# A change to a kernel

A Trainium2 kernel in Tile for eight cores. Each change is traced through the code before it is run; then its result is given, and at the end why.

## The inputs

From the reference program:

~~~python
D_MODEL = 1024
BATCH = 1
SEQ = 1024
DEPTH = 1
CTX_LEN = 256
GRID_W = 64
RG_WIDTH = D_MODEL
RG_HEADS = 8
RG_HEAD_DIM = RG_WIDTH // RG_HEADS
RG_C = 8.0
CONV_WIDTH = 4
CONV_PAD_LO = 1
S5_WIDTH = D_MODEL
S5_GROUP = 16
S5_GROUPS = S5_WIDTH // S5_GROUP
S5_STATE = 64
DT_MIN = 1e-3
DT_MAX = 1e-1
MIX_WIDTH = RG_WIDTH + S5_WIDTH
IN_WIDTH = 2 * RG_WIDTH + S5_WIDTH
D_FF = 4 * D_MODEL
N_MOD = 6
DEEPNORM_ALPHA = (2.0 * DEPTH) ** 0.25
DEEPNORM_BETA = (8.0 * DEPTH) ** -0.25
LN_EPS = 1e-5
kernel_name = 'hybrid_rglru_s5_deepnorm_prefix_dit'
~~~

## The kernel

This version passes the check below. Parts that the changes do not touch are left out, as marked.

~~~python
import math
import numpy as np
import ml_dtypes
from concourse import mybir
import concourse.bass as bass
from concourse.libnrt import PhysicalAddress, logical_to_physical_core_id, get_dma_mask_from_physical
BF = mybir.dt.bfloat16
F32 = mybir.dt.float32
ACT = mybir.ActivationFunctionType
ALU = mybir.AluOpType
DEP = mybir.DependencyInfo(mybir.DependencyClass.Sync, mybir.DependencyReason.DATA)
ORD = mybir.DependencyInfo(mybir.DependencyClass.NoSync, mybir.DependencyReason.DATA)
G8 = [list(range(8))]
ALPHA = 2.0 ** 0.25
EPS = 1e-5
MAGIC = 1.5 * 2.0 ** 23
TWO_PI = 2.0 * math.pi
SIN_SCALE = TWO_PI * (1.0 - 3e-7)
CORES = ("core_a", "core_b", "hbm")
def input_shard_spec():
    s4 = (None, None, CORES, None)
    s5 = (None, None, CORES, None, None)
# ... lines 23 to 44 left out
class Peer:
    def __init__(self, src, dst):
        self.to = dict(pid=dst.pnc, routing_id=dst.rid, dma_engine_mask=get_dma_mask_from_physical(src.phys, dst.phys))
        self.inc = bin(self.to["dma_engine_mask"]).count("1")
def rank_pa(arm, rank):
    phys = logical_to_physical_core_id(arm.logical - arm.logical % 8 + rank, arm.node_id_4)
    return PhysicalAddress.from_phys(phys % 128, node_id=arm.node_id_4)
def constants():
    q = np.arange(8)
    expo = np.zeros((128, 33), np.float32)
    for par in range(2):
        expo[:64, par * 8:par * 8 + 8] = 15 - 2 * q - par
        expo[64:, par * 8:par * 8 + 8] = 2 * q + par
        expo[:64, 16 + par * 8:24 + par * 8] = 2 * q + 1 + par
        expo[64:, 16 + par * 8:24 + par * 8] = 16 - 2 * q - par
    cidx = np.broadcast_to(np.arange(80, dtype=np.float32), (128, 80))
    m16 = (np.arange(128)[:, None] % 16 == np.arange(16)[None, :]).astype(np.float32)
    return np.ascontiguousarray(np.concatenate([expo, cidx, m16], axis=1))
def kernel(tc, ins, outs):
    nc = tc.nc
    V, S, T, P, SP = nc.vector, nc.scalar, nc.tensor, nc.gpsimd, nc.sync
    pid = nc.partition_id()
    class Stream:
        def __init__(self, eng):
            self.eng, self.last, self.bb = eng, None, None
        def behind(self, ins):
            if self.last is not None and self.bb is nc.cur_bb:
                tc.add_manual_dep(ins, self.last.name, ORD, reason="order")
            self.last, self.bb = ins, nc.cur_bb
        def __getattr__(self, name):
            fn = getattr(self.eng, name)
            def call(*a, **k):
                r = fn(*a, **k)
                self.behind(r.ins)
                return r
            return call
    V, S, T, P, SP = (Stream(e) for e in (V, S, T, P, SP))
    def tt(out, a, b, op, eng=V):
        return eng.tensor_tensor(out, a, b, op)
    def ts(out, a, s1, op0, s2=None, op1=None, eng=V):
        if op1 is None:
            return eng.tensor_scalar(out, a, s1, None, op0)
        return eng.tensor_scalar(out, a, s1, s2, op0, op1)
    def after(later, earlier):
        tc.add_manual_dep(later.ins, earlier.ins.name, DEP, reason="pace")
        return later
    with tc.sbuf_pool(name="sb", bufs=1) as pool, tc.psum_pool(name="ps", bufs=8) as psp, \
            tc.tile_pool(name="dr", bufs=1, space=bass.MemoryType.DRAM) as dp:
        glu = pool.tile([128, 8, 1024], BF, name="glu")
        wo = pool.tile([128, 8, 1024], BF, name="wo")
        xtA = pool.tile([128, 8, 64], BF, name="xtA")
        xtB = pool.tile([128, 8, 64], BF, name="xtB")
        gT = pool.tile([128, 8, 128], BF, name="gT")
        rT = pool.tile([128, 8, 128], BF, name="rT")
        front = tc.sbuf_pool(name="front", bufs=1)
        fp = front.__enter__()
        def psum(shape, dt=F32):
            t = psp.tile(shape, dt, tag="ps", name="ps")
            return t
        def r8(ap):
            return ap.rearrange("(k p) -> k p", p=128)
        def ft(shape, name, dt=BF, tag=None):
            return fp.tile(shape, dt, name=name, tag=tag or name)
        vv = ft([128, 2, 8, 16, 16], "vv", tag="C")
        ada1 = ft([128, 8, 256], "ada1", tag="ada")
        pxv = ft([128, 2, 8, 16, 16], "pxv", tag="A")
        tmpa = ft([128, 8, 17, 16], "tmpa", tag="B")
        wsel = ft([128, 8, 240], "wsel", tag="wsel")
        xq = ft([128, 1024], "xq", tag="xq")
        cq = ft([32, 1024], "cq")
        xallA = ft([128, 8, 8, 64], "xallA")
        xallB = ft([128, 8, 8, 64], "xallB")
        xallC = ft([128, 8, 8, 32], "xallC")
        win = ft([128, 8, 3, 128], "win")
        winl = ft([128, 8, 3, 128], "winl")
        m1a = ft([128, 8, 4], "m1a", F32)
        m2a = pool.tile([128, 8, 4], F32, name="m2a")
        c1cm = tc.collective(replica_groups=G8, shared_outs=[t[:] for t in (xallA, xallB, xallC, m1a, rT, gT, m2a)], sems=7)
        c1 = c1cm.__enter__()
        def send(slot, tile, out, in_, **how):
            inc = c1.remote_dma_broadcast_einops(out, in_, remote_sem=c1.sems[slot], **how)
            c1.wait_inc(c1.sems[slot], inc, acquire=[tile[:]])
            P.last, P.bb = c1.last_trigger.ins, nc.cur_bb
            return c1.last_trigger
        def gather(slot, tile, out, in_):
            return send(slot, tile, out, in_, repeat="R p f -> S p R f")
        ident = pool.tile([128, 128], BF, name="ident")
        rowc = ft([16, 128], "rowc")
        rowa = ft([48, 128], "rowa")
        rows = ft([12, 128], "rows")
        prm = ft([8, 3, 2, 64], "prm")
        ldt = ft([8, 2], "ldt")
        cst = ft([128, 129], "cst", F32)
        expo, cidx, m16 = cst[:, 0:33], cst[:, 33:113], cst[:, 113:129]
        bb = ft([128, 2, 8, 16], "bb")
        cc = ft([128, 2, 2, 64], "cc")
        wg = ft([128, 4, 128], "wg")
        ada = ins["ada_w"][0].rearrange("(k p) c -> p k c", p=128)
        wv = ins["w_in"][0].rearrange("(k p) (s c) -> p k s c", p=128, s=3)
        SP.dma_start(out=xq[:], in_=ins["x"][0])
        S.dma_start(out=ident[:], in_=nc.inline_tensor(np.eye(128, dtype=ml_dtypes.bfloat16), name="eye_tab")[:, :])
        S.dma_start(out=rowc[0:8, :], in_=r8(ins["c"][0]))
        S.dma_start(out=rowc[8:16, :], in_=r8(ins["c_ctx"]))
        P.dma_start(out=ldt[:], in_=ins["s5_log_dt"][0].rearrange("d g -> g d"))
        P.dma_start(out=prm[:, 1], in_=ins["s5_a_im"][0].rearrange("d g p -> g d p"))
        P.dma_start(out=prm[:, 0], in_=ins["s5_a_re"][0].rearrange("d g p -> g d p"))
        P.dma_start(out=cst[:], in_=nc.inline_tensor(constants(), name="cst_tab")[:, :])
        S.dma_start(out=cq[:], in_=ins["ctx"][0])
        SP.dma_start(out=ada1[:], in_=ada[:, :, bass.ds(pid * 256, 256)])
        S.dma_start(out=rowa[:], in_=r8(ins["ada_b"][0]))
        SP.dma_start(out=win[:, :, 2, :], in_=wv[:, :, 2, bass.ds(pid * 128, 128)])
        P.dma_start(out=rows[5:7, :], in_=ins["rg_lambda"][0])
        P.dma_start(out=rows[7:9, :], in_=ins["rg_ba"][0])
        P.dma_start(out=rows[9:11, :], in_=ins["rg_bi"][0])
        P.dma_start(out=rows[0:4, :], in_=ins["conv_w"][0])
        P.dma_start(out=rows[4:5, :], in_=ins["conv_b"][:, :])
        P.dma_start(out=rows[11:12, :], in_=ins["s5_d"][:, :])
# ... lines 162 to 166 left out
        bz = ft([128, 2, 1152], "bz")
        rgx = ft([128, 1286], "rgx")
        kt_ = ft([128, 2, 16, 16], "kt_")
        halfpi = ft([128, 1], "halfpi", F32)
        ones = pool.tile([128, 128], BF, name="ones")
        epst = pool.tile([128, 1], F32, name="epst")
        one1 = pool.tile([1, 128], BF, name="one1")
# ... lines 174 to 187 left out
        ptc = psum([128, 16], BF)
        T.transpose(ptc[:], rowc[:], ident[0:16, 0:16])
        vc = ft([128, 16], "vc", F32)
        tnc = ft([128, 16], "tnc", F32)
        S.activation(tnc[:], ptc[:], ACT.Tanh, scale=0.5)
        V.tensor_copy(vc[:], ptc[:])
        S.copy(xtB[:], pxa[:, :, 64:128])
        sil = pool.tile([128, 2, 8], BF, name="sil")
        V.scalar_tensor_tensor(sil[:].rearrange("p a b -> p (a b)"), tnc[:], 1.0, vc[:], ALU.add, ALU.mult)
        V.tensor_copy(wsel[:, :, 112:128], ident[:].rearrange("p (g h) -> p g h", h=16))
        V.tensor_copy(prm[:, 2], ldt[:].unsqueeze(2).to_broadcast([8, 2, 64]))
        pp = psum([128, 3, 8], BF)
        for i in range(3):
            T.transpose(pp[:, i, :], prm[:, i].rearrange("g d p -> g (d p)"), ident[0:8, 0:8])
        pm = psum([128, 2, 2])
        for i in range(2):
            for k in range(8):
                T.matmul(pm[:, i, :], ada1[:, k, i * 128:(i + 1) * 128], sil[:, :, k], start=k == 0, stop=k == 7)
        pv = ft([128, 3, 8], "pv", F32)
        V.tensor_copy(pv[:], pp[:])
        are, aim = pv[:, 0], pv[:, 1]
        small = ft([128, 24, 8], "small", F32)
# ... lines 210 to 214 left out
        ts(Yt, Yt, 1.0 / TWO_PI, ALU.mult)
        ts(t0, Yt, MAGIC, ALU.add, MAGIC, ALU.subtract)
        tt(f1, Yt, t0, ALU.subtract)
        m1 = ft([128, 4], "m1", F32)
        ts(m1[:], pm[:].rearrange("p a b -> p (a b)"), 0.5, ALU.mult)
        gather(1, m1a, m1a[:], m1[:])
        xb_sent = gather(2, xallB, xallB[:].rearrange("p r k t -> p r (k t)"), xtB[:].rearrange("p k t -> p (k t)"))
        pxc = psum([128, 8, 32], BF)
        for k in range(8):
            T.transpose(pxc[:, k, :], cq[:, k * 128:(k + 1) * 128], ident[0:32, 0:32])
        pta = psum([128, 48], BF)
        T.transpose(pta[:], rowa[:], ident[0:48, 0:48])
        ptr_ = psum([128, 12], BF)
        T.transpose(ptr_[:], rows[:], ident[0:12, 0:12])
        pcc = psum([128, 2, 128], BF)
        for i in range(2):
            T.transpose(pcc[:, i, :], cc[:, i].rearrange("q d p -> q (d p)"), ident[:])
        xe = ft([128, 8, 33], "xe", F32)
        fe = ft([128, 8, 33], "fe", F32)
# ... lines 234 to 246 left out
        ab = pool.tile([128, 48], F32, name="ab")
# ... lines 248 to 250 left out
        S.activation(rho, X, ACT.Exp, scale=16.0)
        S.activation(th, X, ACT.Tanh, scale=0.5)
# ... lines 253 to 255 left out
        S.activation(siny, f1, ACT.Sin, scale=SIN_SCALE)
        S.activation(sy, f1, ACT.Sin, scale=SIN_SCALE / 2)
# ... lines 258 to 260 left out
        vec = pool.tile([128, 12], F32, name="vec")
        V.tensor_copy(vec[:], ptr_[:])
        def col(i):
            return vec[:, i:i + 1]
        half = ft([128, 5], "half", F32)
# ... lines 266 to 273 left out
        V.scalar_tensor_tensor(em1, th, 2.0, t0, ALU.mult, ALU.mult)
        m1f = ft([128, 2, 16], "m1f", F32)
        tt(m1f[:].rearrange("p b (r a) -> p r a b", a=2), m1a[:].rearrange("p r (a b) -> p r a b", a=2),
           ab[:, 0:16].rearrange("p (r a) -> p r a", a=2).unsqueeze(3).to_broadcast([128, 8, 2, 2]), ALU.add)
        sc1 = ft([128, 2, 8], "sc1", F32)
        ts(sc1[:], m1f[:, :, 8:16], 1.0, ALU.add)
        xtD = ft([128, 8, 32], "xtD")
        xtE = ft([128, 8, 32], "xtE", F32)
        tt(xtE[:], xtC[:], sc1[:, 1].unsqueeze(2).to_broadcast([128, 8, 32]), ALU.mult)
        tt(xtD[:], xtE[:], m1f[:, 1, 0:8].unsqueeze(2).to_broadcast([128, 8, 32]), ALU.add)
        xc_sent = gather(3, xallC, xallC[:].rearrange("p r k t -> p r (k t)"), xtD[:].rearrange("p k t -> p (k t)"))
        for k in range(8):
            ts(winl[:, k, 2], win[:, k, 2], sc1[:, 0, k:k + 1], ALU.mult)
        shb = ft([128, 8], "shb")
        V.tensor_copy(shb[:], m1f[:, 0, 0:8])
        def xrhs(k, h):
            return (xallA, xallB)[h][:, :, k, :]
        for s in (0, 1):
            after(SP.dma_start(out=win[:, :, s, :], in_=wv[:, :, s, bass.ds(pid * 128, 128)]), xc_sent)
        for d in range(2):
            SP.dma_start(out=wg[:, d], in_=ins["rg_wa"][0, d, 0])
            SP.dma_start(out=wg[:, 2 + d], in_=ins["rg_wi"][0, d, 0])
        pace = []
        def load(out, in_):
            d = SP.dma_start(out=out, in_=in_)
            after(d, pace[-4] if len(pace) >= 4 else xc_sent)
            pace.append(d)
        ada2 = ft([128, 8, 512], "ada2", tag="ada")
        for k in range(0, 8, 2):
            load(ada2[:, k:k + 2], ada[:, k:k + 2, bass.ds(pid * 512 + 2048, 512)])
        rowsb = pool.tile([72, 128], BF, name="rowsb")
        for off, n, cnt in ((0, "s5_glu_b", 8), (8, "b_out", 8), (16, "ln1_g", 8), (24, "ln1_b", 8), (32, "mlp_b2", 8), (40, "mlp_b1", 16)):
            SP.dma_start(out=rowsb[off:off + cnt, :], in_=r8(ins[n][0]))
        gv = ins["s5_glu_w"][0].rearrange("(k p) c -> p k c", p=128)
        wov = ins["w_out"][0].rearrange("(k p) c -> p k c", p=128)
        for k in range(8):
            load(glu[:, k], gv[:, k])
        for k in range(8):
            load(wo[:, k], wov[:, k])
        bias = ft([128, 3], "bias", F32)
        s5u = ft([128, 2, 8, 80], "s5u", tag="s5u")
        pb = psum([128, 3])
        pS = [psum([128, 8, 64]) for _ in range(2)]
        for k in range(8):
            T.matmul(pS[0][:], winl[:, k, 2, :], xrhs(k, 0), start=k == 0, stop=k == 7)
        for k in range(8):
            T.matmul(pb[:, 2:3], win[:, k, 2, :], shb[:, k:k + 1], start=k == 0, stop=k == 7)
        for k in range(8):
            T.matmul(pS[1][:], winl[:, k, 2, :], xrhs(k, 1), start=k == 0, stop=k == 7)
        pSc = psum([128, 256])
        for k in range(8):
            T.matmul(pSc[:], win[:, k, 2, :], xallC[:, :, k, :], start=k == 0, stop=k == 7)
        pw = ft([128, 2, 8, 33], "pw")
        tt(pw[:, 1], xe[:], sne[:], ALU.mult)
        tt(pw[:, 0], xe[:], cse[:], ALU.mult)
        V.tensor_copy(bias[:, 2:3], pb[:, 2:3])
        S.copy(pxv[:, 0], pw[:, 0, :, 0:16].unsqueeze(3).to_broadcast([128, 8, 16, 16]))
        S.activation(s5u[:, 0, :, 16:80], pS[0][:], ACT.Identity, bias=bias[:, 2:3])
        S.copy(pxv[:, 1], pw[:, 1, :, 0:16].unsqueeze(3).to_broadcast([128, 8, 16, 16]))
        tt(t0, sy, sy, ALU.mult)
        ts(cm1, t0, -2.0, ALU.mult)
        V.scalar_tensor_tensor(re, cm1, 1.0, em1, ALU.add, ALU.mult)
        V.scalar_tensor_tensor(im, em1, 1.0, siny, ALU.add, ALU.mult)
# ... lines 337 to 354 left out
        tt(bbar[:, 1], btmp[:, 2], btmp[:, 3], ALU.add)
        ts(nr[:], fr[:], MAGIC, ALU.add, MAGIC, ALU.subtract, eng=P)
        tt(fr[:], fr[:], nr[:], ALU.subtract, eng=P)
        rhoa = ft([128, 8, 80], "rhoa", F32)
        P.tensor_copy(rhoa[:], rho.unsqueeze(2).to_broadcast([128, 8, 80]))
        P.memset(rhoa[:, :, 0:1], 0.0)
        ct = ft([128, 3, 8, 16], "ct")
        S.copy(ct[:, 0].rearrange("p g h -> p (g h)"), pcc[:, 0])
        S.activation(ct[:, 1].rearrange("p g h -> p (g h)"), pcc[:, 1], ACT.Copy, scale=-1.0)
        S.activation(ct[:, 2].rearrange("p g h -> p (g h)"), pcc[:, 0], ACT.Copy, scale=-1.0)
        S.copy(s5u[:, :, :, 0:16], pSc[:].rearrange("p (c q k) -> p k q c", k=2, q=8))
        rots = ft([128, 8, 80], "rots")
        rotc = ft([128, 8, 80], "rotc")
        S.activation(rots[:], fr[:], ACT.Sin, scale=SIN_SCALE)
        S.activation(fr[:], fr[:], ACT.Abs)
        S.activation(rotc[:], fr[:], ACT.Sin, scale=-SIN_SCALE, bias=halfpi[:])
        vt = tmpa[:, :, 0:16]
        def bj(i):
            return bbar[:, i].unsqueeze(2).to_broadcast([128, 8, 16, 16])
        pj = [pxv[:, i] for i in range(2)]
        tt(vv[:, 0], pj[0], bj(0), ALU.mult)
        ts(s5u[:, 1, :, 16:80], pS[1][:], bias[:, 2:3], ALU.add)
        for k in range(8):
            ts(winl[:, k, 0], win[:, k, 0], sc1[:, 0, k:k + 1], ALU.mult)
        tt(vt, pj[1], bj(1), ALU.mult)
        tt(vv[:, 0], vv[:, 0], vt, ALU.subtract)
        tt(vv[:, 1], pj[0], bj(1), ALU.mult)
        tt(vt, pj[1], bj(0), ALU.mult)
        tt(vv[:, 1], vv[:, 1], vt, ALU.add)
        wy = ft([128, 2, 8, 17, 16], "wy")
        tmpc = ft([128, 8, 17, 16], "tmpc")
        def cj(i):
            return ct[:, i].unsqueeze(2).to_broadcast([128, 8, 17, 16])
        tt(wy[:, 1], pw[:, 0, :, 16:33].unsqueeze(3).to_broadcast([128, 8, 17, 16]), cj(1), ALU.mult, eng=P)
        tt(tmpc[:], pw[:, 1, :, 16:33].unsqueeze(3).to_broadcast([128, 8, 17, 16]), cj(2), ALU.mult, eng=P)
        tt(wy[:, 1], wy[:, 1], tmpc[:], ALU.add, eng=P)
        P.tensor_copy(bz[:].rearrange("p i (g x) -> p i g x", x=144)[:, :, :, 0:16], bbar[:])
        u5 = ft([128, 2, 8, 96], "u5")
        def u5part(kt, gq, eng):
            p = psum([128, 4, 80])
            for gi in range(4):
                for q in range(8):
                    T.matmul(p[:, gi], wsel[:, gq * 4 + gi, 112 - 16 * q:240 - 16 * q], s5u[:, kt, q, :], start=q == 0, stop=q == 7)
            (S.copy if eng is S else V.tensor_copy)(u5[:, kt, gq * 4:gq * 4 + 4, 0:80], p[:])
        u5part(0, 0, V)
        u5part(0, 1, V)
        lamn = ft([128, 2], "lamn", F32)
        s2 = ft([128, 2], "s2", F32)
        k4 = ft([128, 2], "k4", F32)
        S.activation(lamn[:], vec[:, 5:7], ACT.Softplus, scale=-1.0)
        gdum = ft([128, 1], "gdum", F32)
        S.activation(gdum[:], lamn[:, 0:1], ACT.Gelu_apprx_tanh)
        px = ft([128, 2, 8, 17, 16], "px", tag="A")
        dcw = ft([128, 4, 128], "dcw")
        for k in range(4):
            ts(dcw[:, k], ident[:], col(k), ALU.mult, 0.5, ALU.mult)
        ts(s2[:], lamn[:], -4.0, ALU.mult)
        ts(k4[:], lamn[:], 2.0, ALU.mult)
        for k in range(8):
            T.matmul(pb[:, 0:1], win[:, k, 0, :], shb[:, k:k + 1], start=k == 0, stop=k == 7)
        V.tensor_copy(bias[:, 0:1], pb[:, 0:1])
        for h in range(2):
            p = psum([128, 8, 64])
            for k in range(8):
                T.matmul(p[:], winl[:, k, 0, :], xrhs(k, h), start=k == 0, stop=k == 7)
            o = rgx[:, 260:1284].rearrange("p (r h w) -> p h r w", h=2, w=64)[:, h]
            if h == 0:
                S.activation(o, p[:], ACT.Identity, bias=bias[:, 0:1])
            else:
                ts(o, p[:], bias[:, 0:1], ALU.add)
        p = psum([128, 256])
        for k in range(8):
            T.matmul(p[:], win[:, k, 0, :], xallC[:, :, k, :], start=k == 0, stop=k == 7)
        S.copy(rgx[:, 1:257], p[:])
        for i in range(2):
            S.copy(px[:, i], pw[:, i, :, 16:33].unsqueeze(3).to_broadcast([128, 8, 17, 16]))
        u5part(1, 0, V)
        u5part(1, 1, V)
        V.tensor_copy(u5[:, :, :, 80:96], u5[:, :, :, 0:16])
        xc = ft([128, 1280], "xc", tag="cq")
        chunks = [(0, 256, 0), (256, 512, 259), (768, 512, 771)]
        for ci, (o, n, b0) in enumerate(chunks):
            p = psum([128, 512])
            for k in range(4):
                T.matmul(p[:, 0:n], dcw[:, k], rgx[:, b0 + k:b0 + k + n], start=k == 0, stop=k == 3)
            if ci == 1:
                ts(xc[:, o:o + n], p[:, 0:n], half[:, 0:1], ALU.add)
            else:
                S.activation(xc[:, o:o + n], p[:, 0:n], ACT.Identity, bias=half[:, 0:1])
        ws = ft([128, 2, 2, 8, 128], "ws", tag="W")
        for i in range(2):
            for kt in range(2):
                pw_ = psum([128, 8, 128], BF)
                for g in range(8):
                    T.transpose(pw_[:, g, :], vv[:, i, g, kt * 8:kt * 8 + 8, :].rearrange("p e h -> p (e h)"), ident[:])
                V.tensor_copy(ws[:, i, kt], pw_[:])
        tr = ft([128, 2, 1280], "tr")
        ti = ft([128, 2, 1280], "ti")
        def gate(w, dst, d):
            for (o, n, b0) in chunks:
                p = psum([128, 512])
                T.matmul(p[:, 0:n], wg[:, w + d], xc[:, o:o + n], start=True, stop=True)
                S.activation(dst[:, d, o:o + n], p[:, 0:n], ACT.Tanh, bias=half[:, 1 + w + d:2 + w + d])
        gate(0, tr, 0)
        sb = ft([128, 2, 8, 80], "sb_", tag="sb")
        for gq in range(2):
            for i in range(2):
                p = psum([128, 4, 80])
                for gi in range(4):
                    g = gq * 4 + gi
                    for kt in range(2):
                        T.matmul(p[0:64, gi], ws[:, i, kt, g, 0:64], u5[:, kt, g, 0:80], start=kt == 0, stop=kt == 1)
                    for kt in range(2):
                        T.matmul(p[64:128, gi], ws[:, i, kt, g, 64:128], u5[:, kt, g, 95:15:-1], start=kt == 0, stop=kt == 1)
                V.tensor_copy(sb[:, i, gq * 4:gq * 4 + 4], p[:])
        gate(0, tr, 1)
        gate(2, ti, 0)
        gate(2, ti, 1)
        gin = ft([128, 2, 8, 80], "gin", tag="gin")
        gt = ft([128, 2, 8, 80], "gt", tag="gt")
        rcb = rotc[:].unsqueeze(1).to_broadcast([128, 2, 8, 80])
        rsb = rots[:].unsqueeze(1).to_broadcast([128, 2, 8, 80])
        tt(gin[:], rcb, sb[:], ALU.mult)
        tt(gt[:], rsb, sb[:], ALU.mult)
# ... lines 479 to 490 left out
        for i, op in ((0, ALU.subtract), (1, ALU.add)):
            tt(hh5[0:64, i], hp[0:64, i], gt2[0:64, 1 - i], op)
            tt(hh5[64:128, i, :, ::-1], hp[64:128, i], gt2[64:128, 1 - i], op)
        tmpb = ft([128, 8, 17, 16], "tmpb", tag="B")
        tt(wy[:, 0], px[:, 0], cj(0), ALU.mult)
        tt(tmpb[:], px[:, 1], cj(1), ALU.mult)
        tt(wy[:, 0], wy[:, 0], tmpb[:], ALU.add)
        pm = psum([128, 4])
        for i in range(4):
            for k in range(8):
                T.matmul(pm[:, i:i + 1], ada2[:, k, i * 128:(i + 1) * 128], sil[:, 0, k:k + 1], start=k == 0, stop=k == 7)
        m2 = pool.tile([128, 4], F32, name="m2")
        ts(m2[:], pm[:], 0.5, ALU.mult)
        gather(6, m2a, m2a[:], m2[:])
        pk = [psum([128, 17, 16]) for _ in range(2)]
        for g in range(8):
            for i in range(2):
                for d in range(2):
                    ps_ = slice(d * 64, d * 64 + 64)
                    T.matmul(pk[d][:], bz[ps_, i, g * 128:(g + 1) * 128], wy[ps_, i, g], start=g == 0 and i == 0, stop=g == 7 and i == 1)
        kmid = ft([128, 16], "kmid", F32)
        V.tensor_copy(kt_[:, 0, 0:7], pk[1][:, 1:8])
        V.tensor_copy(kt_[:, 0, 8:15], pk[0][:, 8:15])
        V.tensor_copy(kt_[:, 1, 0:8], pk[1][:, 8:16])
        V.tensor_copy(kt_[:, 1, 8:16], pk[0][:, 0:8])
        V.scalar_tensor_tensor(kmid[:], m16, col(11), pk[0][:, 16], ALU.mult, ALU.add)
        tt(kt_[:, 0, 7], kmid[:], pk[1][:, 16], ALU.add)
        scr = dp.tile([2, 128, 256], BF, name="scr")
        P.dma_start(out=scr[:].rearrange("u p x -> p u x"), in_=kt_[:].rearrange("p u l h -> p u (l h)"))
        wkk = ft([128, 2, 8, 144], "wkk", tag="wsel")
        for j in range(8):
            o = (7 - j) * 16
            P.dma_start(out=wkk[j * 16:(j + 1) * 16].rearrange("p u g x -> p (u g) x"), in_=scr[:, :, o:o + 144].rearrange("u (g c) x -> c (u g) x", c=16))
        a_ = ft([128, 2, 1280], "a_", F32, tag="W")
        uu = ft([128, 2, 1280], "uu", tag="A")
        for k in range(8):
            ts(winl[:, k, 1], win[:, k, 1], sc1[:, 0, k:k + 1], ALU.mult)
        for k in range(8):
            T.matmul(pb[:, 1:2], win[:, k, 1, :], shb[:, k:k + 1], start=k == 0, stop=k == 7)
        V.tensor_copy(bias[:, 1:2], pb[:, 1:2])
        gg = ft([128, 1024], "gg", tag="fr")
        for h in range(2):
            p = psum([128, 8, 64])
            for k in range(8):
                T.matmul(p[:], winl[:, k, 1, :], xrhs(k, h), start=k == 0, stop=k == 7)
            S.activation(gg[:].rearrange("p (r h w) -> p h r w", h=2, w=64)[:, h], p[:], ACT.Gelu_apprx_tanh, bias=bias[:, 1:2])
        for d in range(2):
            S.activation(uu[:, d], tr[:, d], ACT.Tanh, scale=k4[:, d:d + 1], bias=k4[:, d:d + 1])
        for d in range(2):
            V.scalar_tensor_tensor(ti[:, d], ti[:, d], 1.0, xc[:], ALU.add, ALU.mult)
        gs = ft([128, 8, 2, 64], "gs", tag="s5u")
        for mt in range(2):
            p = psum([128, 8, 64])
            for g in range(8):
                o = p[:, g]
                for i in range(2):
                    e0 = 8 * mt
                    T.matmul(o, wy[:, i, g, e0:e0 + 8, :].rearrange("p l h -> p (l h)"), hh5[:, i, g, :], start=i == 0, stop=False)
                for kt in range(2):
                    wk = wkk[:, 0, g, 0:128] if mt == kt else wkk[:, 1, g, 0:128] if mt < kt else wkk[:, 1, g, 16:144]
                    T.matmul(o, wk, u5[:, kt, g, 16:80], start=False, stop=kt == 1)
            S.activation(gs[:, :, mt, :], p[:], ACT.Gelu_apprx_tanh)
        send(5, gT, gT[:], gs[:].rearrange("p g h w -> p g (h w)"), rearrange="R (S h) g c -> S (g h) R c", sizes={"h": 16})
        ptb = psum([128, 56], BF)
        T.transpose(ptb[:], rowsb[0:56, :], ident[0:56, 0:56])
        vecb = pool.tile([128, 56], F32, name="vecb")
        V.tensor_copy(vecb[:], ptb[:])
        glub, bout, l1g, l1b, mb2, mb1 = (vecb[:, a:b] for a, b in ((0, 8), (8, 16), (16, 24), (24, 32), (32, 40), (40, 56)))
        md = pool.tile([128, 32], F32, name="md")
        tt(md[:], m2a[:].rearrange("p r f -> p (r f)"), ab[:, 16:48], ALU.add)
        g1, sh2, sc2, g2 = md[:, 0:8], md[:, 8:16], md[:, 16:24], md[:, 24:32]
        gb, g1h, glubh, gu, bu, gb2, ga2 = (pool.tile([128, 8], F32, name=n) for n in ("gb", "g1h", "glubh", "gu", "bu", "gb2", "ga2"))
# ... lines 563 to 572 left out
        base = pool.tile([128, 8, 128], BF, name="base")
# ... lines 574 to 597 left out
        wo2 = tp.tile([128, 8, 1024], BF, name="wo2")
        for k in range(8):
            load(wo2[:, k], wov[:, 8 + k])
        w1 = [tp.tile([128, 8, 512], BF, name=f"w1_{i}") for i in range(4)]
        w2 = [tp.tile([128, 4, 1024], BF, name=f"w2_{i}") for i in range(4)]
# ... lines 603 to 610 left out
        lrow = tp.tile([1, 2, 1024], BF, name="lrow")
        for i, n in enumerate(("ln2_g", "ln2_b")):
            P.dma_start(out=lrow[:, i], in_=ins[n][:, :])
        grow = tp.tile([128, 2, 1024], BF, name="grow")
# ... lines 615 to 619 left out
        s5T = tp.tile([128, 8, 128], BF, name="s5T")
        sg = tp.tile([128, 8, 128], BF, name="sg")
# ... lines 622 to 629 left out
        warm = tp.tile([128, 1], F32, name="warm")
        S.activation(warm[:], sg[:, 7, 0:1], ACT.Abs_reciprocal_sqrt, bias=epst[:])
        base1 = tp.tile([128, 8, 128], F32, name="base1")
# ... lines 633 to 639 left out
        vb1 = tp.tile([128, 8, 128], BF, name="vb1")
        sq = tp.tile([128, 8, 128], BF, name="sq")
# ... lines 642 to 653 left out
        msq = tp.tile([128, 128], F32, name="msq")
        mean = tp.tile([128, 128], BF, name="mean")
        var = tp.tile([128, 128], F32, name="var")
        rs = tp.tile([128, 128], BF, name="rs")
# ... lines 658 to 661 left out
        n1 = tp.tile([128, 8, 128], BF, name="n1")
        u2 = tp.tile([128, 8, 128], BF, name="u2")
        u2p = tp.tile([128, 8, 128], BF, name="u2p")
        sendp = tp.tile([128, 8, 128], F32, name="sendp")
        recvp = tp.tile([128, 8, 128], F32, name="recvp")
        oa = tp.tile([128, 2, 8, 512], BF, name="oa")
# ... lines 668 to 677 left out
        with tc.collective(replica_groups=G8, shared_outs=[u2p[:], recvp[:], oa[:]], sems=4) as cl:
# ... lines 679 to 682 left out
            base2 = tp.tile([128, 8, 128], F32, name="base2")
            for k in range(8):
                ts(base2[:, k], n1[:, k], ga2[:, k:k + 1], ALU.mult, gb2[:, k:k + 1], ALU.add, eng=P)
            hm = tp.tile([128, 16, 2, 128], BF, name="hm")
# ... lines 687 to 707 left out
            v2 = tp.tile([128, 8, 128], BF, name="v2")
            sq2 = tp.tile([128, 8, 128], BF, name="sq2")
# ... lines 710 to 721 left out
            st = tp.tile([128, 4], F32, name="st")
# ... lines 723 to 726 left out
            ot = tp.tile([128, 2, 512], BF, name="ot")
# ... lines 728 to 740 left out
~~~

## The check

Each version is built for the chip and then run in the instruction-level simulator with its race detector on. The run must end, and the outputs must be finite and agree with the reference within bounds. A version can fail by a data race, a semaphore race, a deadlock, NaN or inf, wrong values, a read of memory that it has not written, or a refusal by the build. The simulator fills memory that was never written with NaN and refuses most reads of bytes that still belong to an earlier tile. Tile gives a tile its slot at its first write; tiles of one tag take their slots in the order in which the code first writes them, while other ready work may be reordered; a deadlock over slots is found when the kernel is built. The race detector takes semaphore waits and drains, with what follows from them, as order. Queue order serves between TensorE's matmuls and transposes, except in the row-tile case below; on another engine it does not order a compute instruction's write after an earlier compute instruction's read, whatever the distance. It also counts as data races, when nothing orders them, two engines on one PSUM bank and 32-partition quadrant, reads included; two matmuls from different row tiles of one tiling mode into one bank and quadrant; and two Pool instructions in which different Q7 cores both read or both write the same 16 partitions, the cores being counted from each operand's start partition. A wait on an engine's compute instruction covers its earlier compute instructions. Most reads of SBUF or PSUM bytes last written under another tensor's name are refused, padding included.

## Change 1, to the kernel above

~~~diff
--- before.py
+++ after.py
@@ -108,15 +108,15 @@
         vv = ft([128, 2, 8, 16, 16], "vv", tag="C")
         ada1 = ft([128, 8, 256], "ada1", tag="ada")
         pxv = ft([128, 2, 8, 16, 16], "pxv", tag="A")
-        tmpa = ft([128, 8, 17, 16], "tmpa", tag="B")
-        wsel = ft([128, 8, 240], "wsel", tag="wsel")
-        xq = ft([128, 1024], "xq", tag="xq")
-        cq = ft([32, 1024], "cq")
         xallA = ft([128, 8, 8, 64], "xallA")
         xallB = ft([128, 8, 8, 64], "xallB")
         xallC = ft([128, 8, 8, 32], "xallC")
         win = ft([128, 8, 3, 128], "win")
         winl = ft([128, 8, 3, 128], "winl")
+        tmpa = ft([128, 8, 17, 16], "tmpa", tag="B")
+        wsel = ft([128, 8, 240], "wsel", tag="wsel")
+        xq = ft([128, 1024], "xq", tag="xq")
+        cq = ft([32, 1024], "cq")
         m1a = ft([128, 8, 4], "m1a", F32)
         m2a = pool.tile([128, 8, 4], F32, name="m2a")
         c1cm = tc.collective(replica_groups=G8, shared_outs=[t[:] for t in (xallA, xallB, xallC, m1a, rT, gT, m2a)], sems=7)
@@ -145,13 +145,13 @@
         S.dma_start(out=ident[:], in_=nc.inline_tensor(np.eye(128, dtype=ml_dtypes.bfloat16), name="eye_tab")[:, :])
         S.dma_start(out=rowc[0:8, :], in_=r8(ins["c"][0]))
         S.dma_start(out=rowc[8:16, :], in_=r8(ins["c_ctx"]))
-        P.dma_start(out=ldt[:], in_=ins["s5_log_dt"][0].rearrange("d g -> g d"))
-        P.dma_start(out=prm[:, 1], in_=ins["s5_a_im"][0].rearrange("d g p -> g d p"))
-        P.dma_start(out=prm[:, 0], in_=ins["s5_a_re"][0].rearrange("d g p -> g d p"))
+        S.dma_start(out=ldt[:], in_=ins["s5_log_dt"][0].rearrange("d g -> g d"))
+        S.dma_start(out=prm[:, 1], in_=ins["s5_a_im"][0].rearrange("d g p -> g d p"))
+        S.dma_start(out=prm[:, 0], in_=ins["s5_a_re"][0].rearrange("d g p -> g d p"))
         P.dma_start(out=cst[:], in_=nc.inline_tensor(constants(), name="cst_tab")[:, :])
-        S.dma_start(out=cq[:], in_=ins["ctx"][0])
+        P.dma_start(out=cq[:], in_=ins["ctx"][0])
+        P.dma_start(out=rowa[:], in_=r8(ins["ada_b"][0]))
         SP.dma_start(out=ada1[:], in_=ada[:, :, bass.ds(pid * 256, 256)])
-        S.dma_start(out=rowa[:], in_=r8(ins["ada_b"][0]))
         SP.dma_start(out=win[:, :, 2, :], in_=wv[:, :, 2, bass.ds(pid * 128, 128)])
         P.dma_start(out=rows[5:7, :], in_=ins["rg_lambda"][0])
         P.dma_start(out=rows[7:9, :], in_=ins["rg_ba"][0])
@@ -196,13 +196,17 @@
         V.scalar_tensor_tensor(sil[:].rearrange("p a b -> p (a b)"), tnc[:], 1.0, vc[:], ALU.add, ALU.mult)
         V.tensor_copy(wsel[:, :, 112:128], ident[:].rearrange("p (g h) -> p g h", h=16))
         V.tensor_copy(prm[:, 2], ldt[:].unsqueeze(2).to_broadcast([8, 2, 64]))
-        pp = psum([128, 3, 8], BF)
-        for i in range(3):
-            T.transpose(pp[:, i, :], prm[:, i].rearrange("g d p -> g (d p)"), ident[0:8, 0:8])
         pm = psum([128, 2, 2])
         for i in range(2):
             for k in range(8):
                 T.matmul(pm[:, i, :], ada1[:, k, i * 128:(i + 1) * 128], sil[:, :, k], start=k == 0, stop=k == 7)
+        m1 = ft([128, 4], "m1", F32)
+        ts(m1[:], pm[:].rearrange("p a b -> p (a b)"), 0.5, ALU.mult)
+        gather(1, m1a, m1a[:], m1[:])
+        xb_sent = gather(2, xallB, xallB[:].rearrange("p r k t -> p r (k t)"), xtB[:].rearrange("p k t -> p (k t)"))
+        pp = psum([128, 3, 8], BF)
+        for i in range(3):
+            T.transpose(pp[:, i, :], prm[:, i].rearrange("g d p -> g (d p)"), ident[0:8, 0:8])
         pv = ft([128, 3, 8], "pv", F32)
         V.tensor_copy(pv[:], pp[:])
         are, aim = pv[:, 0], pv[:, 1]
@@ -215,10 +219,6 @@
         ts(Yt, Yt, 1.0 / TWO_PI, ALU.mult)
         ts(t0, Yt, MAGIC, ALU.add, MAGIC, ALU.subtract)
         tt(f1, Yt, t0, ALU.subtract)
-        m1 = ft([128, 4], "m1", F32)
-        ts(m1[:], pm[:].rearrange("p a b -> p (a b)"), 0.5, ALU.mult)
-        gather(1, m1a, m1a[:], m1[:])
-        xb_sent = gather(2, xallB, xallB[:].rearrange("p r k t -> p r (k t)"), xtB[:].rearrange("p k t -> p (k t)"))
         pxc = psum([128, 8, 32], BF)
         for k in range(8):
             T.transpose(pxc[:, k, :], cq[:, k * 128:(k + 1) * 128], ident[0:32, 0:32])
@@ -282,12 +282,6 @@
         tt(xtE[:], xtC[:], sc1[:, 1].unsqueeze(2).to_broadcast([128, 8, 32]), ALU.mult)
         tt(xtD[:], xtE[:], m1f[:, 1, 0:8].unsqueeze(2).to_broadcast([128, 8, 32]), ALU.add)
         xc_sent = gather(3, xallC, xallC[:].rearrange("p r k t -> p r (k t)"), xtD[:].rearrange("p k t -> p (k t)"))
-        for k in range(8):
-            ts(winl[:, k, 2], win[:, k, 2], sc1[:, 0, k:k + 1], ALU.mult)
-        shb = ft([128, 8], "shb")
-        V.tensor_copy(shb[:], m1f[:, 0, 0:8])
-        def xrhs(k, h):
-            return (xallA, xallB)[h][:, :, k, :]
         for s in (0, 1):
             after(SP.dma_start(out=win[:, :, s, :], in_=wv[:, :, s, bass.ds(pid * 128, 128)]), xc_sent)
         for d in range(2):
@@ -310,6 +304,14 @@
             load(glu[:, k], gv[:, k])
         for k in range(8):
             load(wo[:, k], wov[:, k])
+        for k in range(8):
+            ts(winl[:, k, 2], win[:, k, 2], sc1[:, 0, k:k + 1], ALU.mult)
+        for k in range(8):
+            ts(winl[:, k, 0], win[:, k, 0], sc1[:, 0, k:k + 1], ALU.mult)
+        shb = ft([128, 8], "shb")
+        V.tensor_copy(shb[:], m1f[:, 0, 0:8])
+        def xrhs(k, h):
+            return (xallA, xallB)[h][:, :, k, :]
         bias = ft([128, 3], "bias", F32)
         s5u = ft([128, 2, 8, 80], "s5u", tag="s5u")
         pb = psum([128, 3])
@@ -320,9 +322,22 @@
             T.matmul(pb[:, 2:3], win[:, k, 2, :], shb[:, k:k + 1], start=k == 0, stop=k == 7)
         for k in range(8):
             T.matmul(pS[1][:], winl[:, k, 2, :], xrhs(k, 1), start=k == 0, stop=k == 7)
+        for k in range(8):
+            T.matmul(pb[:, 0:1], win[:, k, 0, :], shb[:, k:k + 1], start=k == 0, stop=k == 7)
+        pR = [psum([128, 8, 64]) for _ in range(2)]
+        for h in range(2):
+            for k in range(8):
+                T.matmul(pR[h][:], winl[:, k, 0, :], xrhs(k, h), start=k == 0, stop=k == 7)
         pSc = psum([128, 256])
         for k in range(8):
             T.matmul(pSc[:], win[:, k, 2, :], xallC[:, :, k, :], start=k == 0, stop=k == 7)
+        pRc = psum([128, 256])
+        for k in range(8):
+            T.matmul(pRc[:], win[:, k, 0, :], xallC[:, :, k, :], start=k == 0, stop=k == 7)
+        pm = psum([128, 4])
+        for i in range(4):
+            for k in range(8):
+                T.matmul(pm[:, i:i + 1], ada2[:, k, i * 128:(i + 1) * 128], sil[:, 0, k:k + 1], start=k == 0, stop=k == 7)
         pw = ft([128, 2, 8, 33], "pw")
         tt(pw[:, 1], xe[:], sne[:], ALU.mult)
         tt(pw[:, 0], xe[:], cse[:], ALU.mult)
@@ -330,6 +345,7 @@
         S.copy(pxv[:, 0], pw[:, 0, :, 0:16].unsqueeze(3).to_broadcast([128, 8, 16, 16]))
         S.activation(s5u[:, 0, :, 16:80], pS[0][:], ACT.Identity, bias=bias[:, 2:3])
         S.copy(pxv[:, 1], pw[:, 1, :, 0:16].unsqueeze(3).to_broadcast([128, 8, 16, 16]))
+        ts(s5u[:, 1, :, 16:80], pS[1][:], bias[:, 2:3], ALU.add)
         tt(t0, sy, sy, ALU.mult)
         ts(cm1, t0, -2.0, ALU.mult)
         V.scalar_tensor_tensor(re, cm1, 1.0, em1, ALU.add, ALU.mult)
@@ -362,7 +378,6 @@
         S.copy(ct[:, 0].rearrange("p g h -> p (g h)"), pcc[:, 0])
         S.activation(ct[:, 1].rearrange("p g h -> p (g h)"), pcc[:, 1], ACT.Copy, scale=-1.0)
         S.activation(ct[:, 2].rearrange("p g h -> p (g h)"), pcc[:, 0], ACT.Copy, scale=-1.0)
-        S.copy(s5u[:, :, :, 0:16], pSc[:].rearrange("p (c q k) -> p k q c", k=2, q=8))
         rots = ft([128, 8, 80], "rots")
         rotc = ft([128, 8, 80], "rotc")
         S.activation(rots[:], fr[:], ACT.Sin, scale=SIN_SCALE)
@@ -373,14 +388,20 @@
             return bbar[:, i].unsqueeze(2).to_broadcast([128, 8, 16, 16])
         pj = [pxv[:, i] for i in range(2)]
         tt(vv[:, 0], pj[0], bj(0), ALU.mult)
-        ts(s5u[:, 1, :, 16:80], pS[1][:], bias[:, 2:3], ALU.add)
-        for k in range(8):
-            ts(winl[:, k, 0], win[:, k, 0], sc1[:, 0, k:k + 1], ALU.mult)
+        V.tensor_copy(bias[:, 0:1], pb[:, 0:1])
+        rgo = rgx[:, 260:1284].rearrange("p (r h w) -> p h r w", h=2, w=64)
+        S.activation(rgo[:, 0], pR[0][:], ACT.Identity, bias=bias[:, 0:1])
+        ts(rgo[:, 1], pR[1][:], bias[:, 0:1], ALU.add)
+        dcw = ft([128, 4, 128], "dcw")
+        for k in range(4):
+            ts(dcw[:, k], ident[:], col(k), ALU.mult, 0.5, ALU.mult)
         tt(vt, pj[1], bj(1), ALU.mult)
         tt(vv[:, 0], vv[:, 0], vt, ALU.subtract)
         tt(vv[:, 1], pj[0], bj(1), ALU.mult)
         tt(vt, pj[1], bj(0), ALU.mult)
         tt(vv[:, 1], vv[:, 1], vt, ALU.add)
+        S.copy(s5u[:, :, :, 0:16], pSc[:].rearrange("p (c q k) -> p k q c", k=2, q=8))
+        S.copy(rgx[:, 1:257], pRc[:])
         wy = ft([128, 2, 8, 17, 16], "wy")
         tmpc = ft([128, 8, 17, 16], "tmpc")
         def cj(i):
@@ -396,41 +417,24 @@
                 for q in range(8):
                     T.matmul(p[:, gi], wsel[:, gq * 4 + gi, 112 - 16 * q:240 - 16 * q], s5u[:, kt, q, :], start=q == 0, stop=q == 7)
             (S.copy if eng is S else V.tensor_copy)(u5[:, kt, gq * 4:gq * 4 + 4, 0:80], p[:])
-        u5part(0, 0, V)
-        u5part(0, 1, V)
+        px = ft([128, 2, 8, 17, 16], "px")
+        for i in range(2):
+            S.copy(px[:, i], pw[:, i, :, 16:33].unsqueeze(3).to_broadcast([128, 8, 17, 16]))
         lamn = ft([128, 2], "lamn", F32)
         s2 = ft([128, 2], "s2", F32)
         k4 = ft([128, 2], "k4", F32)
         S.activation(lamn[:], vec[:, 5:7], ACT.Softplus, scale=-1.0)
         gdum = ft([128, 1], "gdum", F32)
         S.activation(gdum[:], lamn[:, 0:1], ACT.Gelu_apprx_tanh)
-        px = ft([128, 2, 8, 17, 16], "px", tag="A")
-        dcw = ft([128, 4, 128], "dcw")
-        for k in range(4):
-            ts(dcw[:, k], ident[:], col(k), ALU.mult, 0.5, ALU.mult)
+        for k in range(8):
+            S.activation(winl[:, k, 1], win[:, k, 1], ACT.Copy, scale=sc1[:, 0, k:k + 1])
+        u5part(0, 0, V)
+        u5part(0, 1, V)
         ts(s2[:], lamn[:], -4.0, ALU.mult)
         ts(k4[:], lamn[:], 2.0, ALU.mult)
-        for k in range(8):
-            T.matmul(pb[:, 0:1], win[:, k, 0, :], shb[:, k:k + 1], start=k == 0, stop=k == 7)
-        V.tensor_copy(bias[:, 0:1], pb[:, 0:1])
-        for h in range(2):
-            p = psum([128, 8, 64])
-            for k in range(8):
-                T.matmul(p[:], winl[:, k, 0, :], xrhs(k, h), start=k == 0, stop=k == 7)
-            o = rgx[:, 260:1284].rearrange("p (r h w) -> p h r w", h=2, w=64)[:, h]
-            if h == 0:
-                S.activation(o, p[:], ACT.Identity, bias=bias[:, 0:1])
-            else:
-                ts(o, p[:], bias[:, 0:1], ALU.add)
-        p = psum([128, 256])
-        for k in range(8):
-            T.matmul(p[:], win[:, k, 0, :], xallC[:, :, k, :], start=k == 0, stop=k == 7)
-        S.copy(rgx[:, 1:257], p[:])
-        for i in range(2):
-            S.copy(px[:, i], pw[:, i, :, 16:33].unsqueeze(3).to_broadcast([128, 8, 17, 16]))
-        u5part(1, 0, V)
-        u5part(1, 1, V)
-        V.tensor_copy(u5[:, :, :, 80:96], u5[:, :, :, 0:16])
+        m2 = pool.tile([128, 4], F32, name="m2")
+        ts(m2[:], pm[:], 0.5, ALU.mult)
+        gather(6, m2a, m2a[:], m2[:])
         xc = ft([128, 1280], "xc", tag="cq")
         chunks = [(0, 256, 0), (256, 512, 259), (768, 512, 771)]
         for ci, (o, n, b0) in enumerate(chunks):
@@ -441,13 +445,6 @@
                 ts(xc[:, o:o + n], p[:, 0:n], half[:, 0:1], ALU.add)
             else:
                 S.activation(xc[:, o:o + n], p[:, 0:n], ACT.Identity, bias=half[:, 0:1])
-        ws = ft([128, 2, 2, 8, 128], "ws", tag="W")
-        for i in range(2):
-            for kt in range(2):
-                pw_ = psum([128, 8, 128], BF)
-                for g in range(8):
-                    T.transpose(pw_[:, g, :], vv[:, i, g, kt * 8:kt * 8 + 8, :].rearrange("p e h -> p (e h)"), ident[:])
-                V.tensor_copy(ws[:, i, kt], pw_[:])
         tr = ft([128, 2, 1280], "tr")
         ti = ft([128, 2, 1280], "ti")
         def gate(w, dst, d):
@@ -456,6 +453,42 @@
                 T.matmul(p[:, 0:n], wg[:, w + d], xc[:, o:o + n], start=True, stop=True)
                 S.activation(dst[:, d, o:o + n], p[:, 0:n], ACT.Tanh, bias=half[:, 1 + w + d:2 + w + d])
         gate(0, tr, 0)
+        gate(0, tr, 1)
+        u5part(1, 0, V)
+        u5part(1, 1, V)
+        V.tensor_copy(u5[:, :, :, 80:96], u5[:, :, :, 0:16])
+        tmpb = ft([128, 8, 17, 16], "tmpb", tag="B")
+        tt(wy[:, 0], px[:, 0], cj(0), ALU.mult)
+        tt(tmpb[:], px[:, 1], cj(1), ALU.mult)
+        tt(wy[:, 0], wy[:, 0], tmpb[:], ALU.add)
+        gate(2, ti, 0)
+        gate(2, ti, 1)
+        ws = ft([128, 2, 2, 8, 128], "ws", tag="W")
+        for i in range(2):
+            for kt in range(2):
+                pw_ = psum([128, 8, 128], BF)
+                for g in range(8):
+                    T.transpose(pw_[:, g, :], vv[:, i, g, kt * 8:kt * 8 + 8, :].rearrange("p e h -> p (e h)"), ident[:])
+                V.tensor_copy(ws[:, i, kt], pw_[:])
+        pk = [psum([128, 17, 16]) for _ in range(2)]
+        for g in range(8):
+            for i in range(2):
+                for d in range(2):
+                    ps_ = slice(d * 64, d * 64 + 64)
+                    T.matmul(pk[d][:], bz[ps_, i, g * 128:(g + 1) * 128], wy[ps_, i, g], start=g == 0 and i == 0, stop=g == 7 and i == 1)
+        kmid = ft([128, 16], "kmid", F32)
+        V.tensor_copy(kt_[:, 0, 0:7], pk[1][:, 1:8])
+        V.tensor_copy(kt_[:, 0, 8:15], pk[0][:, 8:15])
+        V.tensor_copy(kt_[:, 1, 0:8], pk[1][:, 8:16])
+        V.tensor_copy(kt_[:, 1, 8:16], pk[0][:, 0:8])
+        V.scalar_tensor_tensor(kmid[:], m16, col(11), pk[0][:, 16], ALU.mult, ALU.add)
+        tt(kt_[:, 0, 7], kmid[:], pk[1][:, 16], ALU.add)
+        scr = dp.tile([2, 128, 256], BF, name="scr")
+        P.dma_start(out=scr[:].rearrange("u p x -> p u x"), in_=kt_[:].rearrange("p u l h -> p u (l h)"))
+        wkk = ft([128, 2, 8, 144], "wkk", tag="wsel")
+        for j in range(8):
+            o = (7 - j) * 16
+            P.dma_start(out=wkk[j * 16:(j + 1) * 16].rearrange("p u g x -> p (u g) x"), in_=scr[:, :, o:o + 144].rearrange("u (g c) x -> c (u g) x", c=16))
         sb = ft([128, 2, 8, 80], "sb_", tag="sb")
         for gq in range(2):
             for i in range(2):
@@ -467,9 +500,6 @@
                     for kt in range(2):
                         T.matmul(p[64:128, gi], ws[:, i, kt, g, 64:128], u5[:, kt, g, 95:15:-1], start=kt == 0, stop=kt == 1)
                 V.tensor_copy(sb[:, i, gq * 4:gq * 4 + 4], p[:])
-        gate(0, tr, 1)
-        gate(2, ti, 0)
-        gate(2, ti, 1)
         gin = ft([128, 2, 8, 80], "gin", tag="gin")
         gt = ft([128, 2, 8, 80], "gt", tag="gt")
         rcb = rotc[:].unsqueeze(1).to_broadcast([128, 2, 8, 80])
@@ -491,40 +521,6 @@
         for i, op in ((0, ALU.subtract), (1, ALU.add)):
             tt(hh5[0:64, i], hp[0:64, i], gt2[0:64, 1 - i], op)
             tt(hh5[64:128, i, :, ::-1], hp[64:128, i], gt2[64:128, 1 - i], op)
-        tmpb = ft([128, 8, 17, 16], "tmpb", tag="B")
-        tt(wy[:, 0], px[:, 0], cj(0), ALU.mult)
-        tt(tmpb[:], px[:, 1], cj(1), ALU.mult)
-        tt(wy[:, 0], wy[:, 0], tmpb[:], ALU.add)
-        pm = psum([128, 4])
-        for i in range(4):
-            for k in range(8):
-                T.matmul(pm[:, i:i + 1], ada2[:, k, i * 128:(i + 1) * 128], sil[:, 0, k:k + 1], start=k == 0, stop=k == 7)
-        m2 = pool.tile([128, 4], F32, name="m2")
-        ts(m2[:], pm[:], 0.5, ALU.mult)
-        gather(6, m2a, m2a[:], m2[:])
-        pk = [psum([128, 17, 16]) for _ in range(2)]
-        for g in range(8):
-            for i in range(2):
-                for d in range(2):
-                    ps_ = slice(d * 64, d * 64 + 64)
-                    T.matmul(pk[d][:], bz[ps_, i, g * 128:(g + 1) * 128], wy[ps_, i, g], start=g == 0 and i == 0, stop=g == 7 and i == 1)
-        kmid = ft([128, 16], "kmid", F32)
-        V.tensor_copy(kt_[:, 0, 0:7], pk[1][:, 1:8])
-        V.tensor_copy(kt_[:, 0, 8:15], pk[0][:, 8:15])
-        V.tensor_copy(kt_[:, 1, 0:8], pk[1][:, 8:16])
-        V.tensor_copy(kt_[:, 1, 8:16], pk[0][:, 0:8])
-        V.scalar_tensor_tensor(kmid[:], m16, col(11), pk[0][:, 16], ALU.mult, ALU.add)
-        tt(kt_[:, 0, 7], kmid[:], pk[1][:, 16], ALU.add)
-        scr = dp.tile([2, 128, 256], BF, name="scr")
-        P.dma_start(out=scr[:].rearrange("u p x -> p u x"), in_=kt_[:].rearrange("p u l h -> p u (l h)"))
-        wkk = ft([128, 2, 8, 144], "wkk", tag="wsel")
-        for j in range(8):
-            o = (7 - j) * 16
-            P.dma_start(out=wkk[j * 16:(j + 1) * 16].rearrange("p u g x -> p (u g) x"), in_=scr[:, :, o:o + 144].rearrange("u (g c) x -> c (u g) x", c=16))
-        a_ = ft([128, 2, 1280], "a_", F32, tag="W")
-        uu = ft([128, 2, 1280], "uu", tag="A")
-        for k in range(8):
-            ts(winl[:, k, 1], win[:, k, 1], sc1[:, 0, k:k + 1], ALU.mult)
         for k in range(8):
             T.matmul(pb[:, 1:2], win[:, k, 1, :], shb[:, k:k + 1], start=k == 0, stop=k == 7)
         V.tensor_copy(bias[:, 1:2], pb[:, 1:2])
@@ -534,10 +530,14 @@
             for k in range(8):
                 T.matmul(p[:], winl[:, k, 1, :], xrhs(k, h), start=k == 0, stop=k == 7)
             S.activation(gg[:].rearrange("p (r h w) -> p h r w", h=2, w=64)[:, h], p[:], ACT.Gelu_apprx_tanh, bias=bias[:, 1:2])
+        a_ = ft([128, 2, 1280], "a_", F32, tag="W")
+        uu = ft([128, 2, 1280], "uu", tag="px")
         for d in range(2):
             S.activation(uu[:, d], tr[:, d], ACT.Tanh, scale=k4[:, d:d + 1], bias=k4[:, d:d + 1])
-        for d in range(2):
-            V.scalar_tensor_tensor(ti[:, d], ti[:, d], 1.0, xc[:], ALU.add, ALU.mult)
+        ts(ti[:, 0], ti[:, 0], 1.0, ALU.add)
+        tt(ti[:, 0], ti[:, 0], xc[:], ALU.mult)
+        tt(ti[:, 1], ti[:, 1], xc[:], ALU.mult, eng=P)
+        tt(ti[:, 1], ti[:, 1], xc[:], ALU.add, eng=P)
         gs = ft([128, 8, 2, 64], "gs", tag="s5u")
         for mt in range(2):
             p = psum([128, 8, 64])
~~~

### Trace

1. Hunks in order.
 - Declarations of `tmpa`, `wsel`, `xq`, `cq` move below `winl`; same shapes and tags.
 - Load queues: `ldt` and two slices of `prm` go from Pool to ScalarE; `cq` and `rowa` from ScalarE to Pool.
 - `m1`, `gather(1)`, `gather(2)` move ahead of `pp`; sems 1 and 2.
 - `winl[:,k,2]`, `shb`, `xrhs` move below the load block, and `winl[:,k,0]` joins them.
 - Matmuls for `pb[:,0:1]`, new `pR` (two banks), `pRc` and the second `pm` are hoisted; tag `ps`, 8 slots.
 - Evacuations of `pS[1]`, `pSc`, `pR`, `pRc` and the build of `dcw` are reordered.
 - `px` gets its own tag; `uu` moves from tag "A" to "px"; `winl[:,k,1]` moves to ScalarE; `m2` and `gather(6)` are hoisted.
 - `ws`, gates, `tmpb`, `wy[:,0]`, `pk`, `kt_`, `scr`, `wkk` are reordered; tags "W", "B", "wsel".
 - `ti` is computed by four `tt`/`ts` calls, two on Pool.

2. Load queues. Does an HWDGE queue accept these loads? The Trainium skill's DMA page ties casts to GpSimd. `ldt` and `prm` are BF; so are `rowa`, `rowc`, `xq`, which HWDGE already loads. The dtypes of `ins["s5_log_dt"]` and the two `a_` arrays are not printed, so no cast is shown. `"d g -> g d"` gives 16 single-element runs, far below 65,535 per engine. `prm[:, 2]` is still written by VectorE after `ldt`, and the transposes into `pp` come after that write.

3. Early gathers. `m1` reads the first `pm`, whose 16 matmuls stand just above. `gather(2)` reads `xtB`, written by `S.copy(xtB[:], pxa[:, :, 64:128])` earlier still. In the printed lines the sem slots stay one per gather or send: 1, 2, 3, 6, 5. `gather(6)` still precedes `send(5, ...)`. Its source `m2` is written by the line directly above it, and `m2a` is first read at `md`. The later `pm = psum([128, 4])` rebinds the name only after `m1` has consumed the old one.

4. Early `winl[:,k,0]`. The `win` slice-0 load is `after(..., xc_sent)`. Could VectorE wait on something behind it? `xc_sent` depends on `xtD`, written before these `ts` calls in VectorE's order. The load needs only that trigger, so VectorE stalls for a finite time and there is no cycle.

5. PSUM slots. At first writes in TensorE order: `pcc` (read by the `ct` copies later), `pS[0]`, `pb`, `pS[1]`, `pR[0]`, `pR[1]`, `pSc`, `pRc`: eight. The second `pm` is a ninth. Can a slot come free while TensorE stands at `pm`? `pS[0]` is released by `S.activation(s5u[:, 0, :, 16:80], ...)`, which needs `bias[:, 2:3]`, copied from `pb`. That copy needs matmuls issued before `pm`, plus the two `pw` multiplies on `xe`, `sne`, `cse`, older values. The ScalarE copy of `pxv[:, 0]` ahead of it needs only `pw`. Nothing on that path needs `pm` or a later matmul. Earlier tiles `pp`, `pxc`, `pta`, `ptr_` have readers earlier in the code: `pv` and `vec` are printed, those of `pxc` and `pta` lie in left-out lines, before `xtC` and `ab` are used.

6. Next trips. `u5part(0,0)` needs `s5u` complete: `pS[1]` by VectorE, columns 0:16 from `pSc` by `S.copy`, both placed before it in their engines' order. `pR` and `pRc` are also evacuated before it. From there `pb`, `pm` and the transient `p` are live, `pm` until `m2`. At `pk`: `pb`, two `pk`, and transients. The `kt_` copies release `pk` before the `sb` evacuations in VectorE order. No slot cycle.

7. The bank of `pb`. `pb[:, 2:3]`, then `pb[:, 0:1]`, each with `start=k == 0`. Starting the second clears has_written bits of the bank, not data, and the first group has already stopped, so column 2 keeps its sum. Tile orders engines on one bank, so the VectorE read of column 2 and the much later column-1 matmuls do not overlap.

8. Values. `rgo[:, 0]` is [128, 8, 64], as is `pR[0]`; slice 1 matches `pR[1]`. Context columns 1:257 come from `pRc`, 256 wide, without bias as before. The conv's `rgx` reads start after all three writers.

9. `winl[:,k,1]` on ScalarE. `ACT.Copy` with `scale=sc1[:, 0, k:k + 1]`, a [128, 1] F32 SBUF pointer; the skill's ScalarE page allows a per-partition scale. Immediate bias, BF in and out, SBUF. Its `win` slice 1 was loaded after `xc_sent`; its first reader is the `gg` matmul.

10. Tags. "A" now holds `pxv` in the printed lines. `px` is written whole by two ScalarE copies and last read by `wy[:, 0]` and `tmpb`; `uu` is first written much later, so its slot wait closes. "B": the last `vt` read precedes `tmpb`. "wsel": `u5part(1,1)` precedes the `wkk` loads. "W": `sb` matmuls, the last readers of `ws`, precede any printed `a_` site. "cq": the `pxc` transposes precede `xc`.

11. Space. Tag "A" drops from 8704 to 8192 bytes while "px" adds 8704: 8192 bytes per partition more. The visible tiles come to roughly 200 KiB against about 208 usable, and several tiles are in left-out lines, so the total cannot be formed; this stays a risk.

12. Reordered `wy` chain. `wy[:, 0]` by VectorE needs `px` and `ct`, both written earlier by ScalarE; `wy[:, 1]` is Pool's. `pk` follows both. The half-row matmuls d=0 and d=1 write different banks, so row tiles do not share one. `scr` and `wkk` keep their write-then-read through tracked tiles.

13. `ti`. Slice 0: (ti + 1) rounded to BF, then times `xc`. Slice 1 on Pool: ti·xc + xc, the same expression with another rounding, around 2^-9 relative. Both Pool instructions start at partition 0, so each core keeps its own 16 partitions, no operand is in PSUM, and Tile orders the in-place pair. Rounding of this size is ordinary for BF here.

14. The hoisted `pm` reads `ada2`, tag "ada". Its slot predecessor `ada1` is last read by the first `pm`, long before, and the four `load` calls fill all eight k before use. They pace on `xc_sent`, not on later work.

15. Weighing. The riskiest new access is the ninth PSUM tile `pm`, closed by the `s5u[:, 0]` activation that frees `pS[0]` without later TensorE work. What remains is the 8 KiB of added SBUF and the undisclosed dtypes of the moved loads. No printed line shows a fault, so the forecast is a pass.

Verdict before the run: it passes the check (chance of passing: 77 in 100).

### Result

The version passed the check.

## Why change 1 passed

A near version read memory that it had not written, or went out of bounds:

~~~text
concourse.bass_interp.WorkerFailure: Worker process crashed during simulation: 1 (exit code 1), 2 (exit code 1), 3 (exit code 1), 4 (exit code 1), 5 (exit code 1), 6 (exit code 1), 7 (exit code 1), 8 (exit code 1)
Worker 1 raised RuntimeError: Attempt to read data for sbuf tensor win_124 (id: 18) accessed memory that's uninitialized
(The other workers' errors are in this exception's `raised`, and on stderr.)
~~~

From that version to this one:

~~~diff
--- before.py
+++ after.py
@@ -283,12 +283,4 @@
         tt(xtD[:], xtE[:], m1f[:, 1, 0:8].unsqueeze(2).to_broadcast([128, 8, 32]), ALU.add)
         xc_sent = gather(3, xallC, xallC[:].rearrange("p r k t -> p r (k t)"), xtD[:].rearrange("p k t -> p (k t)"))
-        for k in range(8):
-            ts(winl[:, k, 2], win[:, k, 2], sc1[:, 0, k:k + 1], ALU.mult)
-        for k in range(8):
-            ts(winl[:, k, 0], win[:, k, 0], sc1[:, 0, k:k + 1], ALU.mult)
-        shb = ft([128, 8], "shb")
-        V.tensor_copy(shb[:], m1f[:, 0, 0:8])
-        def xrhs(k, h):
-            return (xallA, xallB)[h][:, :, k, :]
         for s in (0, 1):
             after(SP.dma_start(out=win[:, :, s, :], in_=wv[:, :, s, bass.ds(pid * 128, 128)]), xc_sent)
@@ -313,4 +305,12 @@
         for k in range(8):
             load(wo[:, k], wov[:, k])
+        for k in range(8):
+            ts(winl[:, k, 2], win[:, k, 2], sc1[:, 0, k:k + 1], ALU.mult)
+        for k in range(8):
+            ts(winl[:, k, 0], win[:, k, 0], sc1[:, 0, k:k + 1], ALU.mult)
+        shb = ft([128, 8], "shb")
+        V.tensor_copy(shb[:], m1f[:, 0, 0:8])
+        def xrhs(k, h):
+            return (xallA, xallB)[h][:, :, k, :]
         bias = ft([128, 3], "bias", F32)
         s5u = ft([128, 2, 8, 80], "s5u", tag="s5u")
~~~

The easiest place to break is the hoisted scaling `ts(winl[:, k, 0], win[:, k, 0], sc1[:, 0, k:k + 1], ALU.mult)`. Slice 0 of `win` gets its bytes only from the loop `for s in (0, 1)`, whose DMA is held by `after(..., xc_sent)`; the early load fills slice 2 alone. In straight code like this, Tile's own dependency on a writer exists only if the writer stands earlier in the code, so a read placed above that loop has no writer to wait for.

The near version did that: its diff shows the scaling of slices 2 and 0 between `xc_sent` and the loop. Its message names `win_124` as an SBUF tensor read uninitialized. It does not name the instruction, but the two versions differ only in where this block stands, the block reads `win` at slices 2 and 0 alone, and slice 2 was loaded long before, so the slice-0 scaling is the reader. The deciding rule comes from the check (unwritten memory may as a rule not be read), and the message shows it applied.

In this version the scaling follows the whole load block, so it waits for the slice-0 DMA. The wait is finite: the DMA needs `xc_sent`, which needs `xtD`, produced before these VectorE instructions. The later readers, the `pb[:, 0:1]`, `pb[:, 1:2]` and `pRc` matmuls and the ScalarE scaling of `win[:, k, 1]`, also stand below the loop.

On a chip. No chip run of this version is shown, and a pass in the simulator leaves that open.

The trace in hindsight. The forecast was right, but the riskiest access named, the ninth PSUM tile `pm`, was not where the near version broke. Step 4 handled the real place: it found the load tied to `xc_sent` and the VectorE stall finite. It asked only about a cycle and did not state that the writer must precede the read in the code. Step 6 is false in "`u5part(0,0)` needs `s5u` complete: `pS[1]` by VectorE": with `kt` 0 it reads `s5u[:, 0]`, filled from `pS[0]` and `pSc`; `pS[1]` fills `s5u[:, 1]`. Step 13's "around 2^-9 relative" is too small for slice 1 wherever `ti` is near -1: there the BF rounding of the product ti·xc stays while the sum ti·xc + xc becomes small, so the error relative to the result can be much larger. Steps 2, 5 and 11 leaned partly on left-out lines. The pass settles, for build and simulator, the dtype doubt on the moved loads, the 8192 added bytes and the PSUM slots.

To carry over. When a computation is hoisted, check for each slice it reads that the DMA filling that slice stands earlier in the code, and that this DMA's own wait does not lead back to the hoisted work.
